# A change to a kernel

A Trainium2 kernel in raw Bass. Each change is traced through the code before it is run; then its result is given, and at the end why.

## The inputs

From the reference program:

~~~python
D_MODEL = 1024
BATCH = 1
SEQ = 2048
DEPTH = 1
CHUNK = 64
EPS = 1e-6
NEG = -1e30
A_HEADS = 8
A_KV_HEADS = 2
A_HEAD_DIM = 64
A_WINDOW = 128
A_WIN_CHUNKS = A_WINDOW // CHUNK
B_HEADS = 8
B_HEAD_DIM = 64
B_KV_RANK = 128
IDX_HEADS = 8
IDX_DIM = 64
TOPK_MAX = 256
Q_BLOCK = 128
REL_BUCKETS = 32
REL_MAX_DIST = 128
N_BIAS_HEADS = A_HEADS + B_HEADS
D_FF = ((-(-8 * D_MODEL // 3)) + 255) // 256 * 256
A_Q_W = A_HEADS * A_HEAD_DIM
A_KV_W = A_KV_HEADS * A_HEAD_DIM
B_Q_W = B_HEADS * B_HEAD_DIM
IDX_Q_W = IDX_HEADS * IDX_DIM
SPLITS = [A_Q_W, A_KV_W, A_KV_W, B_Q_W, B_KV_RANK, IDX_Q_W, IDX_DIM, IDX_HEADS, D_MODEL, D_MODEL]
D_IN = sum(SPLITS)
kernel_name = "hybrid_swa_sink_dsa_gated_trunk"
_drawn_inputs = setup_inputs
def setup_inputs(seed: int = 0) -> dict:
    key = jax.random.key(seed)
    ks = jax.random.split(key, 20)
    f32 = jnp.float32
    def nrm(k, shape, scale):
        return jax.random.normal(k, shape, f32) * scale
    def gain(k, shape):
        return 1.0 + 0.02 * jax.random.normal(k, shape, f32)
    return {
        "x": jax.random.normal(ks[0], (BATCH, SEQ, D_MODEL), f32),
        "norm1_g": gain(ks[1], (DEPTH, D_MODEL)),
        "w_in": nrm(ks[2], (DEPTH, D_MODEL, D_IN), D_MODEL ** -0.5),
        "rel_bias": nrm(ks[3], (REL_BUCKETS, N_BIAS_HEADS), 0.5),
        "sinks": nrm(ks[4], (DEPTH, A_HEADS), 0.5),
        "kv_norm_g": gain(ks[5], (DEPTH, B_KV_RANK)),
        "w_uk": nrm(ks[6], (DEPTH, B_KV_RANK, B_HEAD_DIM), B_KV_RANK ** -0.5),
        "w_uv": nrm(ks[7], (DEPTH, B_KV_RANK, B_HEAD_DIM), B_KV_RANK ** -0.5),
        "w_branch_a": nrm(ks[8], (DEPTH, A_Q_W, D_MODEL), A_Q_W ** -0.5),
        "w_branch_b": nrm(ks[9], (DEPTH, B_Q_W, D_MODEL), B_Q_W ** -0.5),
        "w_out": nrm(ks[10], (DEPTH, D_MODEL, D_MODEL), D_MODEL ** -0.5),
        "norm2_g": gain(ks[11], (DEPTH, D_MODEL)),
        "w_ffn_gate": nrm(ks[12], (DEPTH, D_MODEL, D_FF), D_MODEL ** -0.5),
        "w_ffn_up": nrm(ks[13], (DEPTH, D_MODEL, D_FF), D_MODEL ** -0.5),
        "w_ffn_down": nrm(ks[14], (DEPTH, D_FF, D_MODEL), D_FF ** -0.5),
        "norm_f_g": gain(ks[15], (D_MODEL,)),
    }
def setup_inputs(seed=0):
    import zlib
    import numpy as np
    out = dict(_drawn_inputs(seed))
    spreads = {}
    factors = {'norm1_g': 5.125, 'sinks': 8.0, 'kv_norm_g': 8.0, 'norm2_g': 3.851, 'norm_f_g': 2.862}
    for name, (base, spread) in spreads.items():
        noise = np.random.default_rng([zlib.crc32(name.encode()), seed]).standard_normal(out[name].shape)
        drawn = base * np.exp(spread * noise) if base else spread * noise
        out[name] = __import__('jax').numpy.asarray(drawn.astype(out[name].dtype))
    for name, factor in factors.items():
        out[name] = (out[name] * factor).astype(out[name].dtype)
    return out
~~~

## The kernel

This version passes the check below. Parts that the changes do not touch are left out, as marked.

~~~python
import numpy as np
import concourse.bass as bass
from concourse import mybir
from contextlib import ExitStack
P = 128
ROWS = 512
JT = ROWS // P
HEADS, HD = 8, 64
KVH = 2
NEG = -1e30
EPS = 1e-6
LOWEST = -3e38
SLOTS = 8
# ... lines 14 to 20 left out
    def made(self, sem, key, by=1):
        self.now[sem.name] = self.now.get(sem.name, 0) + by
        self.seen[(sem.name, key)] = self.now[sem.name]
        return by
    def n(self, sem, key):
        return self.known.get((sem.name, key), 1)
def trunk_program(nc, io, known):
# ... lines 28 to 30 left out
    SEQ, D = x.shape[1], x.shape[2]
    DFF = io["w_ffn_gate"].shape[2]
    NB = SEQ // ROWS
    KT = D // P
    ET = HEADS * HD // P
    FT = DFF // P
    TOPK = min(256, SEQ // 4)
    TK = TOPK // P
    PARTS = [range(a, min(a + SLOTS, FT)) for a in range(0, FT, SLOTS)]
    C = Count(known)
    n, made = C.n, C.made
    w_in = io["w_in"][0]
    COL = dict(aq=0, ak=512, av=640, bq=768, lat=1280, iq=1408, ikw=1920, gate=1992)
    with ExitStack() as ctx:
# ... lines 45 to 68 left out
        SS, SQA, SQB, SQC = (new(s, [P, JT], f32) for s in ("SS", "SQA", "SQB", "SQC"))
# ... lines 70 to 106 left out
        KBhi, KBlo = at("KBhi", [P, SEQ], f32r, rX), at("KBlo", [P, SEQ], f32r, rX + 8192)
        VB = at("VB", [P, SEQ // P, P], f32r, rX + 16384)
        AKhi, AKlo = (at(s, [P, KVH, (JT + 1) * P], f32r, rX + 24576 + 5120 * i) for i, s in enumerate(("AKhi", "AKlo")))
        VA = at("VA", [P, JT + 1, KVH, P], f32r, rX + 34816)
        QH = dict(a=at("QA", [P, HEADS, ROWS], f32r, rQ), b=at("QB", [P, HEADS, ROWS], f32r, rM))
# ... lines 112 to 135 left out
        GL = at("GL", [P, 2, 2, ROWS], f32, rM)
        M1 = at("M1", [P, 2, ROWS], f32, rM + 8192)
        MGhi, MGlo = at("MGhi", [P, KT, ROWS], f32r, r3), at("MGlo", [P, KT, ROWS], f32r, r3 + 16384)
        FFhi, FFlo = at("FFhi", [P, SLOTS, ROWS], f32r, r3), at("FFlo", [P, SLOTS, ROWS], f32r, r3 + 16384)
# ... lines 140 to 144 left out
        ftab_ready, ftab_out, tab_in, taba_ready = (sem(s) for s in ("ftab_ready", "ftab_out", "tab_in", "taba_ready"))
# ... lines 146 to 152 left out
        var_ready, std_ready, rinv_ready = sem("var_ready"), sem("std_ready"), sem("rinv_ready")
# ... lines 154 to 161 left out
        a_in, b_in, sc_in = sem("a_in"), sem("b_in"), sem("sc_in")
        relu_ready, score_added, score_ready = sem("relu_ready"), sem("score_added"), sem("score_ready")
        topk_step, dropped, mask_ready = sem("topk_step"), sem("dropped"), sem("mask_ready")
        threshold_set, tiles_counted = sem("threshold_set"), sem("tiles_counted")
        found_ready, tile_signed, big_set, root_loaded = sem("found_ready"), sem("tile_signed"), sem("big_set"), sem("root_loaded")
        gate_ready = sem("gate_ready")
        gate_out = [sem(f"gate_out{i}") for i in range(2)]
        gate_in = [[sem(f"gate_in{i}{s}") for s in "ab"] for i in range(2)]
        masked, negmax, probs, values_done = sem("masked"), sem("negmax"), sem("probs"), sem("values_done")
# ... lines 171 to 175 left out
        gated, merged, m_hi, m_split = sem("gated"), sem("merged"), sem("m_hi"), sem("m_split")
        silu_ready, ff_ready, ff_hi, ff_split = (sem(s) for s in ("silu_ready", "ff_ready", "ff_hi", "ff_split"))
# ... lines 178 to 183 left out
        def bank(key):
# ... lines 185 to 199 left out
        def weights(w, rows, c0, width=P):
            return w[rows[0] * P:(rows[-1] + 1) * P, c0:c0 + width].rearrange("(k p) c -> p k c", p=P)
        def proj_jobs(b, kind, tiles, width=P):
# ... lines 203 to 235 left out
        def units(b, kind):
            return [(b, kind, j, h) for j in range(JT) for h in range(0, HEADS, 4 if kind == "a" else 1)]
# ... lines 238 to 242 left out
        def chunks_of(u):
            b, kind, j, _ = u
            return [(0, LGW)] if kind == "a" else chunks(key_tiles(b, kind, j)[0] * P)
# ... lines 246 to 264 left out
        def probabilities(b, kind, p, h, t):
            i, _, e = pair_heads(b, kind, p)[h]
# ... lines 267 to 277 left out
        def score_times(b):
            times = [first_at(b, "a", p) - 9 for p in range(PAIRS)]
            masks, ring, k = mask_times(b)[PAIRS:], 2 if b else 4, 0
            for p in range(PAIRS):
                for _, u, _ in pair_heads(b, "b", p):
                    for c, w in chunks_of(u):
                        count = len(halves(c, w))
                        for a in range(count):
                            late, soon = masks[k] - (3 if p else 2) - (count - 1 - a), masks[k] - 1
                            times.append(late if k < ring else min(max(late, masks[k - ring]), soon))
                        k += 1
            return rising(times)
# ... lines 290 to 297 left out
        def due(times, i):
            return sum(t == i for t in times)
        FIRST = -9
# ... lines 301 to 324 left out
        first_count = [0]
# ... lines 326 to 334 stand in the diff
            def load_x(b):
# ... lines 336 to 351 left out
            def spill(key):
                kind, b, m = key
                rows = slice(b * ROWS, (b + 1) * ROWS)
                if kind == "iq" and m == 0 and b + 1 < NB:
                    sp.wait_ge(bank_full, n(bank_full, ("xt", b, KT - 1)))
# ... lines 357 to 359 left out
                if kind == "ak":
                    sp.wait_ge(k_ready, n(k_ready, (b, "ak", 2 * KVH - 1)))
                    for i, src in enumerate((AKShi, AKSlo)):
                        made(ak_out, (b, i), 16)
                        sp.dma_start(io["akd"][i, :, :, rows], src[:, :, :].bitcast(f32)).then_inc(ak_out, 16)
# ... lines 365 to 369 left out
                if kind == "bq" and m == 1:
                    sp.wait_ge(k_ready, n(k_ready, (b, "kb", 0)))
                    for i, src in enumerate((KBShi, KBSlo)):
                        made(kb_out, (b, i), 16)
                        sp.dma_start(io["kbd"][i, :, rows], src[:, :].bitcast(f32)).then_inc(kb_out, 16)
                    sp.wait_ge(v_ready, n(v_ready, (b, "vb", 0)))
                    made(vb_out, b, 16)
                    sp.dma_start(io["vbd"][:, b * JT:(b + 1) * JT, :], VBS[:, :, :].bitcast(f32)).then_inc(vb_out, 16)
                if kind == "gate" and m == 2 * KT - 1 and 0 < b < NB - 1:
                    for j in searched(b):
                        spill_scores(b, j)
            def spill_scores(b, j):
                w = width_of(b, j)
# ... lines 383 to 410 stand in the diff
                sp.dma_start(SCD[:, j, 0:w], io["scd"][b, j, :, 0:w]).then_inc(sc_in, 16)
            def load_tables():
                for r in range(2):
                    sp.wait_ge(q_out[r], n(q_out[r], QUERIES[-2 + r]))
                sp.wait_ge(ak_out, n(ak_out, (NB - 1, 1)))
                sp.wait_ge(ftab_out, 256)
                for s, tab in enumerate((TABA, TABB)):
                    skew = bass.AP(io["ft"].tensor, s * HEADS * P * FTW + P - 1, [[FTW - 1, P], [P * FTW, HEADS], [1, BAND]])
                    sp.dma_start(tab[:, :, :], skew).then_inc(tab_in, 16)
            def first_attention(t):
                if t == 22:
                    load_tables()
                if t == 23:
# ... lines 424 to 439 stand in the diff
                if t == 31:
# ... lines 441 to 447 stand in the diff
                k, width = src.shape[1], src.shape[2]
# ... lines 449 to 452 left out
                first_attention(i - PROJ + len(projections(NB - 1)))
# ... lines 454 to 460 left out
                b = key[2] if key[0] == "fd" else key[1]
                LAST = PARTS[-1][0]
                if b + 1 < NB:
# ... lines 464 to 479 stand in the diff
                    sp.dma_start(GFB[:, :], io["norm_f_g"].partition_broadcast(P)).then_inc(gf_in, 16)
                if key == ("fd", LAST, b, 1, len(PARTS[-1]) // 2 - 1):
# ... lines 482 to 484 left out
            for j in range(JT):
                sp.wait_ge(out_done[j], 16 * NB)
        @block.gpsimd
        def _(pool):
            def attend(b, first_job):
                def add_sink(i):
                    u = units(b, "a")[i]
                    h0 = u[3]
                    pool.wait_ge(masked, n(masked, (u, 0)))
                    nc.gpsimd.tensor_tensor(SN[:, i % 4, :], SINK[:, h0:h0 + 4], MX[:, i % 4, :], ALU.subtract
                                            ).then_inc(sink_ready, made(sink_ready, u))
                def whole_sums(kind, q):
                    j, hs = q // 2, slice(4 * (q % 2), 4 * (q % 2) + 4)
                    if kind == "b" and len(chunks_of(units(b, "b")[4 * q])) == 1:
                        return
                    last = (b, "a", 2 * q + 1) if kind == "a" else (units(b, "b")[4 * q + 3], 1)
                    pool.wait_ge(probs, n(probs, last))
                    nc.gpsimd.tensor_tensor(RS[:, j, hs], RS[:, j, hs], ES[:, j, hs], ALU.add
                                            ).then_inc(sums_whole, made(sums_whole, (b, kind, q)))
                if b == 0:
                    pool.wait_ge(ident_in, 16)
                    nc.gpsimd.tensor_tensor(FOLD[:, :], IDENT[:, 0:HD], IDENT[:, HD:P], ALU.add).then_inc(fold_set, 1)
                for i in range(FIRST, len(all_groups(b)) + AFTER):
                    for kind, q in QUADS:
                        if i == quad_end(b, kind, q):
                            whole_sums(kind, q)
                    for u in range(PAIRS // 2):
                        if i == first_at(b, "a", 2 * u + 1) - 6:
                            add_sink(u)
                    if i == first_at(b, "b", 0):
                        split(first_job)
                        split(first_job + 1)
# ... lines 517 to 533 left out
        def _(pe):
# ... lines 535 to 544 left out
            def drained(kind):
                for sem_, key in releases[kind][-len(rings[kind]):]:
                    pe.wait_ge(sem_, n(sem_, key))
# ... lines 548 to 551 left out
            def job(mhi, mlo, release, ready=None, todo=None, owed=0, beside=None):
# ... lines 553 to 558 left out
                for s in range(k):
                    if ready is not None:
                        pe.wait_ge(ready[0], n(ready[0], (*ready[1], s)))
# ... lines 562 to 568 left out
            def branch(b, m, s, beside=None):
# ... lines 570 to 572 left out
                for c in range(2):
# ... lines 574 to 577 left out
                    for e in range(ET):
                        if m + c == 0:
                            pe.wait_ge(os_ready, n(os_ready, (b, s, e)))
                        if beside is not None:
                            beside(c * ET + e)
# ... lines 583 to 589 stand in the diff
                        i = job_no[0]
                        job_no[0] += 1
                        hi, lo = (w[i % 2][:, :, :].rearrange("p (k s) c -> p k (s c)", k=2) for w in (WHI, WLO))
                        pe.wait_ge(w_split, i + 1)
                        for j in range(JT):
                            r = slice(j * P, (j + 1) * P)
                            for kk in range(2):
                                s = 2 * q + kk
                                if half == 0 and j == 0:
                                    pe.wait_ge(ready, n(ready, (b, part[s])))
                                last = three(dst[j][:, :], shi[:, s, r], slo[:, s, r], hi[:, kk, :], lo[:, kk, :],
# ... lines 601 to 606 stand in the diff
                    yield
                    pe.wait_ge(ready, n(ready, (*key[1:], k)))
# ... lines 609 to 611 left out
                yield
# ... lines 613 to 630 left out
            def project(b):
# ... lines 632 to 654 left out
                for s, (kind, m) in enumerate(SECOND):
# ... lines 656 to 663 left out
                    if s == 0:
                        drained("low")
# ... lines 666 to 680 left out
                    if s == KVSLOT:
# ... lines 682 to 686 left out
                        dst = take("bank", v_ready, (b, "vb", 0), ("vb", b))
                        for j in range(JT):
                            last = three(dst[:, j * HD:(j + 1) * HD], LThi[:, j * P:(j + 1) * P], LTlo[:, j * P:(j + 1) * P],
                                         WUVhi[:, :], WUVlo[:, :], True, True)
# ... lines 691 to 698 stand in the diff
                        v, s0, g = tiles * P, (first - b * JT + 1) * P, h0 // (HEADS // KVH)
                        dst = take("logits", masked, (u, 0))
                        for i in range(4):
                            d, q = dst[:, i * BAND:i * BAND + v], QH["a"][:, h0 + i, j * P:(j + 1) * P]
                            nc.tensor.matmul(d, q, AKhi[:, g, s0:s0 + v], start=True, stop=False)
                            last = nc.tensor.matmul(d, q, AKlo[:, g, s0:s0 + v], start=False, stop=True)
                            if i == 3:
# ... lines 706 to 712 stand in the diff
                    for u in units(b, "b"):
                        _, _, j, h0 = u
                        tiles = key_tiles(b, "b", j)[0]
                        q = QH["b"][:, h0, j * P:(j + 1) * P]
                        for c, w in chunks_of(u):
                            dst = take("logits", masked, (u, c)) if b else take("low", masked, (u, c), ("lg", u))
# ... lines 719 to 765 left out
                def out_transposes(kind, j):
# ... lines 767 to 770 left out
                        last = nc.tensor.transpose(dst[:, e, :], ON[j % 2][:, 2 * e:2 * e + 2, :].rearrange("p h d -> p (h d)"),
                                                   IDENT[:, :])
# ... lines 773 to 780 stand in the diff
                        next(scores)
                    if i >= 0:
                        values(*seq[i])
# ... lines 784 to 788 left out
                drained("logits")
# ... lines 790 to 795 left out
                drained("values")
# ... lines 797 to 806 stand in the diff
                            branch(b, m, s)
                rows(("wo",), b, MGhi, MGlo, range(KT), m_split)
                def turn(tiles):
                    dst = [take("low", h_split, (b, 1, k), ("x2t", b, k)) for k in tiles]
# ... lines 811 to 821 left out
                for part in PARTS:
                    for i in part:
                        if i == 0:
                            job(H2hi, H2lo, (silu_ready, (b, i)), ready=(h_split, (b, 1)), beside=turn_more)
# ... lines 826 to 832 stand in the diff
            def full(key):
                act.wait_ge(bank_full, n(bank_full, key))
                return bank(key)
            def root(which):
                act.wait_ge(var_ready, n(var_ready, which))
                nc.scalar.activation(RV[:, :], RV[:, :], ACT.Sqrt).then_inc(std_ready, made(std_ready, which))
# ... lines 839 to 868 left out
            def root_rows(b):
                act.wait_ge(var_ready, n(var_ready, (b, 0)))
                nc.scalar.activation(SS[:, :], SS[:, :], ACT.Sqrt).then_inc(std_ready, made(std_ready, (b, 0)))
# ... lines 872 to 874 left out
            for s in range(2):
                bk = full(("ft", s))
# ... lines 877 to 883 stand in the diff
                        _, _, j, h0 = u
# ... lines 885 to 895 left out
                    for p in range(PAIRS):
# ... lines 897 to 899 left out
                        for s in range(len(chunks_of(heads[0][1]))):
                            for i, u, _ in heads:
                                _, _, j, h0 = u
# ... lines 903 to 908 left out
                def x_copy(kind, q):
                    act.wait_ge(values_done, n(values_done, last_group(b, kind, 2 * q + 1)))
                    if QUADS.index((kind, q)) >= 2:
                        act.wait_ge(trans_full, n(trans_full, ("x", b) + QUADS[QUADS.index((kind, q)) - 2]))
# ... lines 913 to 919 left out
                seq = all_groups(b)
# ... lines 921 to 926 stand in the diff
                        act.wait_ge(trans_full, n(trans_full, key))
                        if i >= 3:
                            act.wait_ge(values_done, n(values_done, (b,) + seq[i - 3]))
# ... lines 930 to 934 left out
                    for _ in range(due(exp_times(b), i)):
                        next(probabilities_)
                    for kind, q in QUADS:
# ... lines 938 to 948 stand in the diff
                for _, j, h, c, w in score_units(b):
                    key = (b, j, h, c)
# ... lines 951 to 988 left out
            def project(b):
                rows = slice(b * ROWS, (b + 1) * ROWS)
# ... lines 991 to 1056 left out
            for b in range(NB):
                project(b)
            for _ in early:
                pass
            for b in range(NB):
# ... lines 1062 to 1082 stand in the diff
                for m in range(KT):
# ... lines 1084 to 1091 stand in the diff
                    act.dma_start(X1[:, j, :], x[0, b * ROWS + j * P:b * ROWS + (j + 1) * P, :]).then_inc(xr_in[j], 16)
                def square(stage, half, j):
                    act.wait_ge(rows_added, n(rows_added, (b, stage, half, j)))
                    if last_square[0] is not None:
# ... lines 1096 to 1100 left out
                def root_row(stage, which, j):
                    act.wait_ge(rows_squared, n(rows_squared, (b, stage, 1, j)))
                    nc.scalar.activation(SS[:, j:j + 1], SQB[:, j:j + 1], ACT.Sqrt, bias=SQC[:, j:j + 1], scale=1.0 / D
                                         ).then_inc(std_ready, made(std_ready, (b, which, j)))
# ... lines 1105 to 1111 stand in the diff
                    nc.scalar.activation(XH[:, j, :], X1[:, j, :], ACT.Copy, scale=SS[:, j:j + 1]
                                         ).then_inc(rows_normed[1], made(rows_normed[1], (b, j)))
                last_square = [None]
                look("wo")
# ... lines 1116 to 1128 left out
                for part in PARTS:
                    for i in part:
                        bk = full(("fg", b, i))
                        if i >= 2:
                            act.wait_ge(ff_ready, n(ff_ready, (b, i - 2)))
# ... lines 1134 to 1153 stand in the diff
            def full(key):
                dve.wait_ge(bank_full, n(bank_full, key))
                return bank(key)
            def reciprocal_std(which, key, width):
                dve.wait_ge(logits_full, n(logits_full, key))
                bk = logits(key)[:, 0:ROWS]
                nc.vector.tensor_scalar(RV[:, :], bk, 1.0 / width, EPS, ALU.mult, ALU.add
                                        ).then_inc(var_ready, made(var_ready, which))
                dve.wait_ge(std_ready, n(std_ready, which))
                nc.vector.reciprocal(RV[:, :], RV[:, :]).then_inc(rinv_ready, made(rinv_ready, which))
                dve.wait_ge(rinv_ready, n(rinv_ready, which))
            def scaled_rows(b):
# ... lines 1166 to 1169 left out
                dve.wait_ge(std_ready, n(std_ready, (b, 0)))
                nc.vector.reciprocal(SS[:, :], SS[:, :]).then_inc(rinv_ready, made(rinv_ready, (b, 0)))
                dve.wait_ge(rinv_ready, n(rinv_ready, (b, 0)))
# ... lines 1173 to 1270 left out
            def attend(b):
                def masks():
                    for p in range(PAIRS):
                        i, u, e0 = pair_heads(b, "a", p)[0]
                        _, _, j, h0 = u
# ... lines 1276 to 1292 left out
                    for p in range(PAIRS):
# ... lines 1294 to 1301 left out
                        for i, u, _ in pair_heads(b, "b", p):
                            j, slot = u[2], i % LGRING[b]
                            for s, (c, cw) in enumerate(chunks_of(u)):
# ... lines 1305 to 1307 left out
                                nc.vector.tensor_tensor_reduce(
                                    LGB[b][slot][:, c:c + cw], scores_bank(u, c)[:, 0:cw], mask_of(b)[:, j, c:c + cw], 1.0,
                                    MXB[:, slot, 0:1] if s else LOWEST, ALU.subtract, ALU.max, MXB[:, slot, s:s + 1]
                                    ).then_inc(masked, made(masked, (u, c)))
                                if s + 1 == len(chunks_of(u)):
                                    dve.wait_ge(masked, n(masked, (u, c)))
# ... lines 1314 to 1327 left out
                def invert(kind, q):
# ... lines 1329 to 1331 left out
                    nc.vector.reciprocal(RS[:, j, hs], RS[:, j, hs]).then_inc(inverted, made(inverted, (b, kind, q)))
# ... lines 1333 to 1336 left out
                seq = all_groups(b)
# ... lines 1338 to 1343 stand in the diff
                        dve.wait_ge(pt_hi, n(pt_hi, key))
                        nc.vector.tensor_tensor(PTlo[r][:, 0:w, :], trans(key)[:, 0:w, :], PThi[r][:, 0:w, :].bitcast(f32),
                                                ALU.subtract).then_inc(pt_ready, made(pt_ready, key))
                        next(ending[0], None)
                    for _ in range(due(mask_times(b), i)):
# ... lines 1349 to 1384 left out
            def project(b):
# ... lines 1386 to 1393 left out
                rows = slice(b * ROWS, (b + 1) * ROWS)
# ... lines 1395 to 1407 left out
                for s, (kind, m) in enumerate(SECOND):
# ... lines 1409 to 1453 left out
                    if b + 1 == NB and s == len(SECOND) - 2:
                        dve.wait_ge(tab_in, 32)
                        for h in range(HEADS):
                            nc.vector.tensor_tensor(TABA[:, h, :], TABA[:, h, :], BANDM[:, :], ALU.add).then_inc(taba_ready, 1)
# ... lines 1458 to 1464 left out
            for b in range(NB):
                project(b)
            for _ in early:
                pass
# ... lines 1469 to 1479 stand in the diff
                    dve.wait_ge(bank_full, n(bank_full, ("br", b, m, s)))
                    bk = branch_bank(b, m, s)
                    if s == 0:
                        if m >= 2:
                            dve.wait_ge(merged, n(merged, (b, m - 2)))
                        nc.vector.tensor_tensor(M1[:, m % 2, :], bk[:, :], GL[:, m % 2, s, :], ALU.mult
                                                ).then_inc(gated, made(gated, (b, m, s)))
                        continue
                    nc.vector.tensor_tensor(bk[:, :], bk[:, :], GL[:, m % 2, s, :], ALU.mult).then_inc(gated, made(gated, (b, m, s)))
                    dve.wait_ge(gated, n(gated, (b, m, s)))
# ... lines 1490 to 1493 left out
                def add_row(stage, before, half, q, j):
                    dve.wait_ge(bank_full, n(bank_full, rows_job(stage, b, half, q, j)))
                    if before is None:
                        dve.wait_ge(xr_in[j], n(xr_in[j], b))
                    else:
                        dve.wait_ge(rows_added, n(rows_added, (b, before, half, j)))
                    c = X1[:, j, half * ROWS:(half + 1) * ROWS]
                    nc.vector.tensor_tensor(c, rows_bank(stage, b, half, j)[:, :], c, ALU.add
                                            ).then_inc(rows_added, made(rows_added, (b, stage, half, j)))
                def half_mean(stage, which):
                    dve.wait_ge(rows_squared, n(rows_squared, (b, stage, 0, JT - 1)))
                    nc.vector.tensor_scalar(SQC[:, :], SQA[:, :], 1.0 / D, EPS, ALU.mult, ALU.add
                                            ).then_inc(var_ready, made(var_ready, (b, which)))
                def inverse(which, j):
                    dve.wait_ge(std_ready, n(std_ready, (b, which, j)))
                    nc.vector.reciprocal(SS[:, j:j + 1], SS[:, j:j + 1]).then_inc(rinv_ready, made(rinv_ready, (b, which, j)))
# ... lines 1510 to 1514 left out
                for j in range(JT + 1):
                    if j < JT:
                        add_row(("wo",), None, 1, KT // 2 - 1, j)
                    if j:
                        inverse(1, j - 1)
                        if j % 2:
                            dve.wait_ge(rinv_ready, n(rinv_ready, (b, 1, j - 1)))
# ... lines 1522 to 1529 left out
                for part in PARTS:
                    for i in part:
                        bk = full(("fu", b, i))
                        dve.wait_ge(silu_ready, n(silu_ready, (b, i)))
                        nc.vector.tensor_tensor(bk[:, :], bk[:, :], SL[:, i % 2, :], ALU.mult
                                                ).then_inc(ff_ready, made(ff_ready, (b, i)))
# ... lines 1536 to 1557 stand in the diff
                        yield
                ending[0] = scaled_out(b)
            for _ in ending[0]:
                pass
# ... lines 1562 to 1567 left out
def _constants():
# ... lines 1569 to 1575 left out
    half = P // 2
# ... lines 1577 to 1582 left out
def build(nc, shapes, known):
    f32 = mybir.dt.float32
    io = {name: nc.dram_tensor(f"in_{name}", shape, f32, kind="ExternalInput").ap() for name, shape in shapes.items()}
    io["out"] = nc.dram_tensor("out_0", shapes["x"], f32, kind="ExternalOutput").ap()
    io["ft"] = nc.dram_tensor("ft", (2 * HEADS, P, FTW), f32).ap()
    seq, d = shapes["x"][1:]
    blocks, tiles = seq // ROWS, seq // P
    io["gates"] = nc.dram_tensor("gates", (blocks, 2 * d // P, P, ROWS), f32).ap()
    io["qsp"] = nc.dram_tensor("qsp", (2, blocks, HEADS // 2, P, 2 * ROWS), f32).ap()
    io["akd"] = nc.dram_tensor("akd", (2, P, KVH, seq), f32).ap()
    io["vad"] = nc.dram_tensor("vad", (P, tiles, KVH * P), f32).ap()
    io["kbd"] = nc.dram_tensor("kbd", (2, P, seq), f32).ap()
    io["vbd"] = nc.dram_tensor("vbd", (P, tiles, P), f32).ap()
    io["scd"] = nc.dram_tensor("scd", (blocks, JT, P, seq), f32).ap()
# ... lines 1597 to 1608 left out
~~~

## The check

Each version is built for the chip and then run in the instruction-level simulator with its race detector on. The run must end, and the outputs must be finite and agree with the reference within bounds. A version can fail by a data race, a semaphore race, a deadlock, NaN or inf, wrong values, a read of memory that it has not written, or a refusal by the build. The simulator fills memory that was never written with NaN and refuses most reads of bytes that still belong to an earlier tile.

## Change 1, to the kernel above

~~~diff
--- before.py
+++ after.py
@@ -326,9 +326,9 @@
         for b in range(NB):
             first_step.append(first_step[-1] + STEPS)
             first_count.append(first_count[-1] + STEPS * len(search_halves(b)[1]))
-        def search_slots(phase, part, half):
+        def search_slots(phase, part, at_):
             last = part is PARTS[-1]
-            return 2 if phase == "wo" else 1 + last if phase == "ff" else 2 if last or half else 3
+            return 2 if phase == "wo" else 2 - at_ % 2 * (not last) if phase == "ff" else 2 if last or at_ else 3
         block = ctx.enter_context(nc.Block())
         @block.sync
         def _(sp):
@@ -383,28 +383,27 @@
                 sp.wait_ge(score_ready, n(score_ready, (b, j)))
                 made(sc_out, (b, j), 16)
                 sp.dma_start(io["scd"][b, j, :, 0:w], SCP[:, j, 0:w]).then_inc(sc_out, 16)
-            def load_window(b):
+            def load_window(b, i):
                 lead = P if b else 0
                 keys = slice(b * ROWS - lead, (b + 1) * ROWS)
-                for i, dst in enumerate((AKhi, AKlo)):
-                    sp.dma_start(dst[:, :, P - lead:].bitcast(f32), io["akd"][i, :, :, keys]).then_inc(a_in, 16)
-                    made(a_in, (b, i), 16)
-                sp.dma_start(VA[:, 1 - lead // P:, :, :].bitcast(f32).rearrange("p j g d -> p j (g d)"),
-                             io["vad"][:, b * JT - lead // P:(b + 1) * JT, :]).then_inc(a_in, 16)
-                made(a_in, (b, 2), 16)
-            def load_keys(b):
+                made(a_in, (b, i), 16)
+                if i < 2:
+                    sp.dma_start((AKhi, AKlo)[i][:, :, P - lead:].bitcast(f32), io["akd"][i, :, :, keys]).then_inc(a_in, 16)
+                else:
+                    sp.dma_start(VA[:, 1 - lead // P:, :, :].bitcast(f32).rearrange("p j g d -> p j (g d)"),
+                                 io["vad"][:, b * JT - lead // P:(b + 1) * JT, :]).then_inc(a_in, 16)
+            def load_keys(b, i):
                 keys = slice(0, (b + 1) * ROWS)
-                for i, dst in enumerate((KBhi, KBlo)):
-                    sp.dma_start(dst[:, keys].bitcast(f32), io["kbd"][i, :, keys]).then_inc(b_in, 16)
-                    made(b_in, (b, i), 16)
-            def load_latent(b):
-                sp.dma_start(VB[:, 0:(b + 1) * JT, :].bitcast(f32), io["vbd"][:, 0:(b + 1) * JT, :]).then_inc(b_in, 16)
-                made(b_in, (b, 2), 16)
-            def load_queries(b, kind):
-                s = a_in if kind == "a" else b_in
-                sp.dma_start(QH[kind][:, :, :].bitcast(f32).rearrange("p (m s) r -> p m (s r)", s=2),
-                             io["qsp"]["ab".index(kind), b].rearrange("m p c -> p m c")).then_inc(s, 16)
-                made(s, (b, 3), 16)
+                made(b_in, (b, i), 16)
+                if i < 2:
+                    sp.dma_start((KBhi, KBlo)[i][:, keys].bitcast(f32), io["kbd"][i, :, keys]).then_inc(b_in, 16)
+                else:
+                    sp.dma_start(VB[:, 0:(b + 1) * JT, :].bitcast(f32), io["vbd"][:, 0:(b + 1) * JT, :]).then_inc(b_in, 16)
+            def load_queries(b, kind, i):
+                s, q = a_in if kind == "a" else b_in, QH[kind][:, 4 * i:4 * i + 4, :].bitcast(f32)
+                made(s, (b, 3 + i), 16)
+                sp.dma_start(q.rearrange("p (m s) r -> p m (s r)", s=2),
+                             io["qsp"]["ab".index(kind), b, 2 * i:2 * i + 2].rearrange("m p c -> p m c")).then_inc(s, 16)
             def load_scores(b, j):
                 w = width_of(b, j)
                 made(sc_in, (b, j), 16)
@@ -424,16 +423,19 @@
                     sp.wait_ge(mask_ready, n(mask_ready, (0, JT - 1)))
                     sp.wait_ge(bank_full, n(bank_full, ("iwt", NB - 1)))
                     sp.wait_ge(va_out, n(va_out, NB - 1))
-                    load_window(0)
+                    for i in range(3):
+                        load_window(0, i)
                 if t == 24:
                     sp.wait_ge(kb_out, n(kb_out, (NB - 1, 1)))
                     sp.wait_ge(vb_out, n(vb_out, NB - 1))
-                    load_latent(0)
+                    load_keys(0, 2)
                 if t == 28:
                     sp.wait_ge(logits_full, n(logits_full, ("idx",) + score_units(NB - 1)[-1][0:4]))
-                    load_queries(0, "a")
+                    load_queries(0, "a", 0)
+                    load_queries(0, "a", 1)
                 if t == 29:
-                    load_keys(0)
+                    load_keys(0, 0)
+                    load_keys(0, 1)
                     spill_scores(NB - 1, 0)
                 if t == 30:
                     spill_scores(NB - 1, 1)
@@ -441,7 +443,8 @@
                     spill_scores(NB - 1, 2)
                 if t == 32:
                     spill_scores(NB - 1, 3)
-                    load_queries(0, "b")
+                    load_queries(0, "b", 0)
+                    load_queries(0, "b", 1)
             load_x(0)
             LAG, PROJ = 6, NB * len(projections(0))
             for i, (key, src) in enumerate(JOBS):
@@ -464,16 +467,16 @@
                     if key[0] == "br" and key[3] and key[2] < KT:
                         sp.wait_ge(bank_full, n(bank_full, ("br", b, 0, 0)))
                         load_scores(b + 1, key[2] // 2)
-                    if key == ("fd", LAST, b, 0, 2):
-                        sp.wait_ge(mask_ready, n(mask_ready, (b + 1, JT - 1)))
-                        load_window(b + 1)
-                    if key == ("fd", LAST, b, 1, 0):
+                    if key[0] in ("fg", "fu") and key[2] in range(LAST + 3, FT):
+                        k = 2 * (key[2] - LAST - 3) + (key[0] == "fu")
+                        if k == 0:
+                            sp.wait_ge(mask_ready, n(mask_ready, (b + 1, JT - 1)))
+                        (load_window if k < 3 else load_keys)(b + 1, k % 3)
+                    if key in (("fd", LAST, b, 0, 2), ("fd", LAST, b, 1, 0)):
                         sp.wait_ge(bank_full, n(bank_full, ("fu", b, FT - 1)))
-                        load_queries(b + 1, "a")
-                    if key == ("fd", LAST, b, 1, 2):
-                        load_keys(b + 1)
-                        load_latent(b + 1)
-                        load_queries(b + 1, "b")
+                        load_queries(b + 1, "a", key[3])
+                    if key in (("fd", LAST, b, 1, 1), ("fd", LAST, b, 1, 2)):
+                        load_queries(b + 1, "b", key[4] - 1)
                 if key == ("fg", b, LAST + 2):
                     sp.wait_ge(bank_full, n(bank_full, rows_job(("fd", PARTS[-2][0]), b, 1, len(PARTS[-2]) // 2 - 1, JT - 1)))
                     made(gf_in, b, 16)
@@ -583,7 +586,7 @@
                         last = three(dst[:, :], hi[:, e, c * P:(c + 1) * P], lo[:, e, c * P:(c + 1) * P], OThi[s][:, e, :],
                                      OTlo[s][:, e, :], e == 0, e == ET - 1)
                     last.then_inc(bank_full, made(bank_full, ("br", b, m + c, s)))
-            def rows(stage, b, shi, slo, part, ready):
+            def rows(stage, b, shi, slo, part, ready, beside=iter(())):
                 for half in range(D // ROWS):
                     dst = [take("bank" if half else "low", rows_added, (b, stage, half, j), (*stage, b, half, j)) for j in range(JT)]
                     for q in range(len(part) // 2):
@@ -601,6 +604,8 @@
                                              s == 0, s == len(part) - 1)
                             if j == JT - 1 or q == len(part) // 2 - 1:
                                 last.then_inc(bank_full, made(bank_full, rows_job(stage, b, half, q, j)))
+                            if half and (q, j) >= (len(part) // 2 - 2, 2):
+                                next(beside, None)
             def square_sums(key, squares, ready, release):
                 dst = take("logits", *release)[:, 0:ROWS]
                 for k in range(squares.shape[1]):
@@ -691,8 +696,7 @@
                         last.then_inc(bank_full, made(bank_full, ("vb", b)))
             def attend(b):
                 def queries_keys():
-                    pe.wait_ge(a_in, n(a_in, (b, 2)))
-                    pe.wait_ge(a_in, n(a_in, (b, 3)))
+                    pe.wait_ge(a_in, n(a_in, (b, 4)))
                     for u in units(b, "a"):
                         _, _, j, h0 = u
                         tiles, first = key_tiles(b, "a", j)
@@ -706,7 +710,7 @@
                                 last.then_inc(logits_full, made(logits_full, (u, 0)))
                             if i % 2:
                                 yield
-                    pe.wait_ge(b_in, n(b_in, (b, 3)))
+                    pe.wait_ge(b_in, n(b_in, (b, 4)))
                     pe.wait_ge(tab_in, 32)
                     if b == 0:
                         drained("logits")
@@ -773,8 +777,14 @@
                     last.then_inc(trans_full, made(trans_full, ("on", b, kind, j)))
                 seq = all_groups(b)
                 scores = queries_keys()
+                drained("low")
+                for i in range(FIRST, -2):
+                    for _ in range(due(score_times(b), i)):
+                        next(scores)
+                    yield
+                drained("bank")
                 pe.wait_ge(fold_set, 1)
-                for i in range(FIRST, len(seq)):
+                for i in range(-2, len(seq)):
                     if 0 <= i + 2 < len(seq):
                         transposes(*seq[i + 2])
                     for _ in range(due(score_times(b), i)):
@@ -797,10 +807,10 @@
                 drained("trans")
             for b in range(NB):
                 project(b)
+            ahead = [iter(())]
             for b in range(NB):
-                drained("bank")
-                drained("low")
-                attend(b)
+                for _ in ahead[0] if b else attend(b):
+                    pass
                 for m in range(0, KT, 2):
                     for s in range(2):
                         if m or s:
@@ -826,7 +836,11 @@
                         else:
                             job(H2hi, H2lo, (silu_ready, (b, i)))
                         job(H2hi, H2lo, (ff_split, (b, i)))
-                    rows(("fd", part[0]), b, FFhi, FFlo, part, ff_split)
+                    if part is PARTS[-1] and b + 1 < NB:
+                        ahead[0] = attend(b + 1)
+                        rows(("fd", part[0]), b, FFhi, FFlo, part, ff_split, ahead[0])
+                    else:
+                        rows(("fd", part[0]), b, FFhi, FFlo, part, ff_split)
         @block.scalar
         def _(act):
             SCALE = HD ** -0.5
@@ -877,7 +891,7 @@
                 nc.scalar.copy(FT16[:, s, :], bk[0:HEADS, 0:FTW]).then_inc(ftab_ready, made(ftab_ready, s))
             nc.scalar.copy(WUKhi[:, :], WU[:, 0:2 * HD]).then_inc(wu_hi, 1)
             nc.scalar.copy(WUVhi[:, :], WU[:, 2 * HD:3 * HD]).then_inc(wu_hi, 1)
-            def attend(b, load_gates):
+            def attend(b):
                 def exps():
                     for p in range(PAIRS):
                         i, u, e0 = pair_heads(b, "a", p)[0]
@@ -921,6 +935,8 @@
                 probabilities_ = exps()
                 free = 14 if b > 1 else 11
                 for i in range(FIRST, len(seq) + AFTER):
+                    if i == -2:
+                        yield
                     if 0 <= i < len(seq):
                         key = (b,) + seq[i]
                         r, w = (n(pt_hi, key) - 1) % 3, 2 * len(groups(*key[0:3])[key[3]])
@@ -938,11 +954,21 @@
                         if i == quad_end(b, kind, q) + 2:
                             x_copy(kind, q)
                     if i == len(seq) - 2:
-                        load_gates()
+                        load_gates(b)
                     e = i - end_at(b, "b", free) - 1
                     if 0 <= e < ET:
                         act.wait_ge(trans_full, n(trans_full, last_group(b, "b", free)))
                         split_head(b, 0, e)
+            def load_gate(b, m, s):
+                if m >= 2:
+                    act.wait_ge(gated, n(gated, (b, m - 2, s)))
+                act.dma_start(GL[:, m % 2, s, :], io["gates"][b, s * KT + m]).then_inc(gate_in[m % 2][s], 16)
+                made(gate_in[m % 2][s], (b, m), 16)
+            def load_gates(b):
+                act.wait_ge(masked, n(masked, (units(b, "b")[-1], chunks_of(units(b, "b")[-1])[-1][0])))
+                for m in range(2):
+                    for s in range(2):
+                        load_gate(b, m, s)
             def split_head(b, s, e):
                 nc.scalar.copy(OThi[s][:, e, :], (OTA, OTB)[s][:, e, :]).then_inc(oh_ready, made(oh_ready, (b, s, e)))
             def relus(b):
@@ -1062,21 +1088,13 @@
                 if b == 0:
                     for r in range(2):
                         act.wait_ge(gate_out[r], 16 * NB * KT)
+                    ahead = [attend(0)]
                 found = counts(b + 1) if b + 1 < NB else iter(())
-                def look(phase, part=None, half=0):
-                    for _ in range(search_slots(phase, part, half)):
+                def look(phase, part=None, at_=0):
+                    for _ in range(search_slots(phase, part, at_)):
                         next(found, None)
-                def load_gate(m, s):
-                    if m >= 2:
-                        act.wait_ge(gated, n(gated, (b, m - 2, s)))
-                    act.dma_start(GL[:, m % 2, s, :], io["gates"][b, s * KT + m]).then_inc(gate_in[m % 2][s], 16)
-                    made(gate_in[m % 2][s], (b, m), 16)
-                def load_gates():
-                    act.wait_ge(masked, n(masked, (units(b, "b")[-1], chunks_of(units(b, "b")[-1])[-1][0])))
-                    for m in range(2):
-                        for s in range(2):
-                            load_gate(m, s)
-                attend(b, load_gates)
+                for _ in ahead[0]:
+                    pass
                 act.wait_ge(ot_ready, n(ot_ready, (b, "b", JT - 1)))
                 for e in range(ET):
                     split_head(b, 1, e)
@@ -1084,8 +1102,8 @@
                     act.wait_ge(merged, n(merged, (b, m)))
                     nc.scalar.copy(MGhi[:, m, :], branch_bank(b, m, 1)[:, :]).then_inc(m_hi, made(m_hi, (b, m)))
                     if m + 2 < KT:
-                        load_gate(m + 2, 0)
-                        load_gate(m + 2, 1)
+                        load_gate(b, m + 2, 0)
+                        load_gate(b, m + 2, 1)
                 act.wait_ge(bank_full, n(bank_full, ("br", b, KT - 1, 1)))
                 for j in range(JT):
                     made(xr_in[j], b, 16)
@@ -1105,7 +1123,7 @@
                 def load_root(which):
                     act.wait_ge(var_ready, n(var_ready, (b, which)))
                     if b or which > 1:
-                        act.wait_ge(root_loaded, n(root_loaded, (b, 1) if which > 1 else (b - 1, 2)))
+                        act.wait_ge(root_loaded, n(root_loaded, (b, 1) if which > 1 else (b - 1, 1)))
                     nc.scalar.activation(ROOT[:, :], SQC[:, 0:1], ACT.Sqrt).then_inc(root_loaded, made(root_loaded, (b, which)))
                 def scale_row(j):
                     act.wait_ge(rinv_ready, n(rinv_ready, (b, 1, j)))
@@ -1134,20 +1152,23 @@
                         nc.scalar.activation(SL[:, i % 2, :], bk[:, :], ACT.Silu).then_inc(silu_ready, made(silu_ready, (b, i)))
                         act.wait_ge(ff_ready, n(ff_ready, (b, i)))
                         nc.scalar.copy(FFhi[:, i - part[0], :], bank(("fu", b, i))[:, :]).then_inc(ff_hi, made(ff_hi, (b, i)))
-                        look("ff", part)
+                        look("ff", part, i)
                     look("fd", part)
                     if part is PARTS[-1]:
                         for half in range(D // ROWS):
-                            if half:
+                            if half and b + 1 == NB:
                                 load_root(2)
+                            elif half:
+                                for _ in found:
+                                    pass
+                                ahead[0] = attend(b + 1)
+                                next(ahead[0])
                             for j in range(JT):
                                 square(("fd", part[0]), half, j)
                                 if half:
                                     root_row(("fd", part[0]), 2, j)
                     else:
                         look("fd", part, 1)
-                for _ in found:
-                    pass
         @block.vector
         def _(dve):
             SCALE = HD ** -0.5
@@ -1338,6 +1359,8 @@
                 maxima = masks()
                 free = 14 if b > 1 else 11
                 for i in range(FIRST, len(seq) + AFTER):
+                    if i == -2:
+                        yield
                     if 0 <= i < len(seq):
                         key = (b,) + seq[i]
                         r, w = (n(pt_hi, key) - 1) % 3, 2 * len(groups(*key[0:3])[key[3]])
@@ -1469,11 +1492,13 @@
             for b in range(NB):
                 if b == 0:
                     dve.wait_ge(sc_out, n(sc_out, (NB - 1, JT - 1)))
-                dve.wait_ge(taba_ready, HEADS)
-                attend(b)
+                    dve.wait_ge(taba_ready, HEADS)
+                    ahead = [attend(0)]
+                for _ in ahead[0]:
+                    pass
                 found = search(b + 1) if b + 1 < NB else iter(())
-                def look(phase, part=None, half=0):
-                    for _ in range(search_slots(phase, part, half)):
+                def look(phase, part=None, at_=0):
+                    for _ in range(search_slots(phase, part, at_)):
                         next(found, None)
                 for m, s in BRANCHES:
                     dve.wait_ge(gate_in[m % 2][s], n(gate_in[m % 2][s], (b, m)))
@@ -1536,22 +1561,25 @@
                         dve.wait_ge(ff_hi, n(ff_hi, (b, i)))
                         nc.vector.tensor_tensor(FFlo[:, i - part[0], :], bk[:, :], FFhi[:, i - part[0], :].bitcast(f32),
                                                 ALU.subtract).then_inc(ff_split, made(ff_split, (b, i)))
-                        look("ff", part)
+                        look("ff", part, i)
                     for half in range(D // ROWS):
                         if half == 0 or part is not PARTS[-1]:
                             look("fd", part, half)
                         if half and part is PARTS[-1]:
                             half_mean(("fd", part[0]), 2)
+                            for _ in found:
+                                pass
+                            if b + 1 < NB:
+                                ahead[0] = attend(b + 1)
+                                next(ahead[0])
                         for j in range(JT):
                             add_row(("fd", part[0]), before, half, len(part) // 2 - 1, j)
                     before = ("fd", part[0])
-                for _ in found:
-                    pass
-                for j in range(JT):
-                    inverse(2, j)
                 def scaled_out(b):
                     dve.wait_ge(gf_in, n(gf_in, b))
                     for j in range(JT):
+                        dve.wait_ge(std_ready, n(std_ready, (b, 2, j)))
+                        nc.vector.reciprocal(SS[:, j:j + 1], SS[:, j:j + 1]).then_inc(rinv_ready, made(rinv_ready, (b, 2, j)))
                         dve.wait_ge(rinv_ready, n(rinv_ready, (b, 2, j)))
                         nc.vector.scalar_tensor_tensor(X1[:, j, :], X1[:, j, :], SS[:, j:j + 1], GFB[:, :], ALU.mult, ALU.mult
                                                        ).then_inc(y_ready, made(y_ready, (b, j)))
~~~

### Trace

1. The diff, in order.
 - `search_slots`: more search steps in the "ff" phase.
 - SP loaders: window, key and query loads are cut into single DMAs on `a_in` and `b_in`, writing AKhi/AKlo, VA, KBhi/KBlo, VB and QH.
 - SP `first_attention`: the same loads for block 0.
 - SP job loop: window and keys move up to the `fg`/`fu` jobs; queries go at four `fd` jobs.
 - PE `rows`: a `beside` generator is stepped during half 1.
 - PE `queries_keys`: waits become `(b, 4)`.
 - PE `attend`: a prologue FIRST..-3, `drained("bank")` after it, and the block loop with `ahead`.
 - ACT: `attend` yields at i = -2; `load_gate(s)` hoisted; `load_root(2)` only in the last block; `root_loaded` key changed.
 - DVE: `attend` yields at -2 and is started before half 1's `add_row`; `inverse(2, j)` moves into `scaled_out`.

2. Loader indices. D_FF = 2816, so FT = 22, PARTS are 0..7, 8..15 and 16..21, and LAST = 16. `key[2] in range(19, 22)` gives k = 0 (fg19), 1 (fu19), 2 (fg20), 3 (fu20), 4 (fg21), 5 (fu21). k < 3 calls `load_window(b + 1, 0..2)`; k = 3..5 calls `load_keys` with k % 3 = 0, 1, 2. All six occur once. The `fd` jobs of the last part have three q per half. `(0,2)` and `(1,0)` load QA parts 0 and 1 through key[3]; `(1,1)` and `(1,2)` load QB parts 0 and 1 through key[4] - 1. Complete.

3. Query shapes. `QH[kind][:, 4*i:4*i+4, :]` is [128, 4, 512], rearranged to [128, 2, 1024]. The source `qsp[kind, b, 2*i:2*i+2]` is [2, 128, 1024], rearranged to [128, 2, 1024]. They match, and i = 0, 1 covers all 8 heads. Dim 0 stays the partition. VA: for b = 0, lead = 0 and the destination is `VA[:, 1:]`, four tiles from four; for b > 0, five from five.

4. Can a semaphore wait be met by the wrong DMAs? Each block adds five increments of 16 to `a_in` and to `b_in`, so `(b, 4)` is 80(b+1) if made last. For `a_in` the order is 0, 1, 2, 3, 4. For `b_in` in block 0 it is 2 (t=24), 0, 1 (t=29), 3, 4 (t=32); later blocks use 0, 1, 2, 3, 4. Index 4 is last each time, so the wait asks for the full total. The Trainium skill's DMA page warns that partial counts with two DMAs in flight prove nothing; a full total does not have that defect. The old wait on `(b, 2)` is gone.

5. Does SP deadlock on `mask_ready (b+1, JT-1)` at fg19? If the search needed steps behind job fg19, DVE would wait for PE, PE for weights, and SP for DVE. Steps available before the old wait at fd(0,2), apart from "wo": ff 16·1 + 6·2 = 28; fd parts 0 and 1, 3+2 each = 10; `look("fd", part, 0)` of the last part, 2. Sum 40. New, through i = 18: the first two parts give 8·2 + 8·1 = 24; i = 16, 17, 18 give 6; the fd looks give 10. Sum 40. The totals agree, and i = 18 needs only fu18, loaded before fg19. ACT's `look` calls give the same sum. STEPS is left out, but the number of steps available is unchanged at the wait. Closed.

6. Do the earlier loads overwrite live bytes? AK/VA at rX + 24576 and above were already loaded behind `mask_ready` only, before the `fu` wait. KB and VB at rX now lose the preceding wait on `("fu", b, FT-1)`, and SL, H2 or others could matter. The lines placing those buffers are left out, so the overlap cannot be settled. The queries keep their `fu` wait: both QA jobs repeat it and QB follows in SP order.

7. PE prologue. In `rows`, `half and (q, j) >= (1, 2)` holds for (1,2), (1,3), (2,0..3): six `next` calls, i = -9..-4. The next block's loop resumes at i = -3, then `drained("bank")`, then -2 onward with the first transposes. Does PE stall on `a_in (b, 4)` at (1,2)? QA part 1 belongs to job (1,0), and q = 1 already requires the later job (1,1), so SP has issued it. PSUM: half 1 takes "bank", half 0 "low". `drained("low")` precedes the first score and waits for half 0's `rows_added`, issued by DVE before its prologue. Banks of half 1 are waited for before transposes and values begin. The bank map is left out, but this drain order fits logits and low sharing banks.

8. Is there a cycle over PE, DVE and ACT? DVE runs half 0 adds, `half_mean`, prologue, then half 1 adds. `half_mean` needs ACT's half 0 squares, which come before ACT's prologue. DVE's prologue masks need PE logits. PE's half 1 rows need banks released earlier, and its logits need `masked`, made by this same DVE prologue. PE's i = -3 step does not wait for half 1 adds; only `drained("bank")` does. ACT's half 1 squares follow its prologue and depend on DVE afterwards. An exp needing `sink_ready` needs Pool's `attend`, which Pool reaches after the last fd splits; those depend on PE progress and on SP's weight loads. No cycle.

9. SQC without `load_root(2)`. For b < NB-1 nothing on ACT waits for `var_ready (b, 2)` before `root_row` reads `bias=SQC[:, j:j+1]`. Is it a race? `square` of half 1 waits for `rows_added (b, stage, 1, j)`, attached to an `add_row` issued on DVE after `half_mean`. The Trainium skill's PSUM page calls the VectorE queue strict FIFO, and engine-attached updates fire on completion. The kernel uses the same reasoning when `half_mean` waits only for `(…, 0, JT - 1)` and reads all four SQA columns. The write is ordered.

10. The root. `load_root(1)` now waits for `(b - 1, 1)`, which is made in every block; `(b - 1, 2)` no longer would be. `(b, 1)` for the last block exists. ROOT is a [..] dummy result, so dropping it changes no value.

11. `scaled_out` waits for `std_ready (b, 2, j)`, takes the reciprocal, waits for `rinv_ready`, then reads SS. The same-engine hazard is covered. It is stepped at i >= 0 of the resumed attend, after ACT's four `root_row` calls, which precede ACT's own resumption. X1's half 1 adds are earlier on DVE, and ACT's squares precede `std_ready`.

12. Hoisted names: `load_gate(b, m, s)` and `load_gates(b)` pass b everywhere, and the gates still load at `len(seq) - 2`. `taba_ready` and `tab_in` are monotone, so one wait at b = 0 serves. The last block has `found` empty and no new `ahead`; block 0 starts `attend(0)` on all three engines.

13. Early attention writes masked logits, maxima and exps while PE still reads FFhi/FFlo at r3. The generators stop before PT work at i = -2 on all sides. The places of those logit buffers are left out; nothing printed puts them in r3.

14. Weighing: no printed line gives a fault. The riskiest access is the SQC read, closed by `rows_added` after `half_mean`; the riskiest wait is `mask_ready` at fg19, closed by 40 against 40. Residual risk is an unseen overlap in rX or r3, which would be a race. The forecast is a pass.

Verdict before the run: it passes the check (chance of passing: 77 in 100).

### Result

The version passed the check.

## Why change 1 passed

A near version deadlocked:

~~~text
DeadlockException: Deadlock detected!
simulate(): machine quiescent with 50 timeline(s) still parked — deadlock:
  core 0 I-11494: parked on SemWait { wait: SyncWait { sync_type: semaphore, id: 177, ant_name: Some("masked"), wait_mode: sem_ge_imm, wait_value: Some(44), wait_reg: None }, receive_overhead_ns: 29 }
  core 0 I-2518: parked on SemWait { wait: SyncWait { sync_type: semaphore, id: 177, ant_name: Some("masked"), wait_mode: sem_ge_imm, wait_value: Some(44), wait_reg: None }, receive_overhead_ns: 35 }
[cut]
~~~

From that version to this one:

~~~diff
--- before.py
+++ after.py
@@ -1579,5 +1579,6 @@
                     dve.wait_ge(gf_in, n(gf_in, b))
                     for j in range(JT):
-                        inverse(2, j)
+                        dve.wait_ge(std_ready, n(std_ready, (b, 2, j)))
+                        nc.vector.reciprocal(SS[:, j:j + 1], SS[:, j:j + 1]).then_inc(rinv_ready, made(rinv_ready, (b, 2, j)))
                         dve.wait_ge(rinv_ready, n(rinv_ready, (b, 2, j)))
                         nc.vector.scalar_tensor_tensor(X1[:, j, :], X1[:, j, :], SS[:, j:j + 1], GFB[:, :], ALU.mult, ALU.mult
~~~

The riskiest place is the deferred output step. `ending[0] = scaled_out(b)` only makes a generator. Its body is stepped by `next(ending[0], None)` inside the next block's attention, when the vector loop's own `b` has moved on. The passing lines name `(b, 2, j)` inside `scaled_out(b)`, where `b` is the parameter and still the old block, so they wait for roots that ScalarE issues before it resumes attention.

The near version called `inverse(2, j)` there. That function has no block parameter; it reads the loop's `b`. Stepped in block 1's attention, block 0's output therefore waited for `std_ready` of `(1, 2, j)`, which ScalarE makes only at the end of block 1. VectorE stopped, and its later masks were never made.

The message fits. Block 0 makes 8 + 32 = 40 `masked` increments if only the printed kinds count, so 44 is the fourth in block 1, where this generator is stepped. The two printed instructions wait on `masked`. The wait at the root of the cycle is likely VectorE's on `std_ready`, since the list is cut. The rule comes from the code: Python looks up an enclosing variable when the function runs.

The trace in hindsight. The forecast was right. Step 11 reached the deciding place: "`scaled_out` waits for `std_ready (b, 2, j)`", stepped after attention resumes. It did not ask which `b` that is, so the risk of late binding was closed only in part.

Recounted: 40 search steps against 40, six `next` calls for i = -9..-4, five increments per block on each load semaphore, and matching query and VA shapes. 

Steps 6, 7 and 13 rested on left-out buffer and bank places, and step 5 on the left-out STEPS. Step 10's "dummy result" for ROOT was a guess. The pass settles these doubts for the simulator only; the chip was not run.

To carry over. When a step moves into a generator that is resumed in a later loop trip, check every helper it calls for loop variables taken from the enclosing scope. Semaphore keys must name the block that the generator was made for, as through its own parameter or that of the function around it, not the loop's variable.
